# A change to a kernel

A Trainium2 kernel in raw Bass. Each change is traced through the code before it is run; then its result is given, and at the end why.

## The inputs

From the reference program:

~~~python
D_MODEL = 1024
BATCH = 1
SEQ = 256
DEPTH = 2
GRID_W = 64
CTX_LEN = 256
EPS = 1e-6
N_MOD = 6
HEAD_DIM = 64
N_Q_HEADS = 8
N_KV_HEADS = 2
Q_PER_KV = N_Q_HEADS // N_KV_HEADS
WINDOW = 128
ATTN_BLOCK = 128
BAND = 3 * ATTN_BLOCK
ROPE_BASE = 10000.0
FNET_GROUPS = 4
FNET_GROUP_DIM = 128
FNET_WIDTH = FNET_GROUPS * FNET_GROUP_DIM
HYENA_WIDTH = 512
HYENA_ORDER = 2
SHORT_CONV = 3
FILTER_EMB = 33
FILTER_BANDS = (FILTER_EMB - 1) // 2
FILTER_HIDDEN = 64
DECAY_TARGET = 1e-2
FAST_DECAY_PCT = 0.3
SLOW_DECAY_PCT = 1.5
ATTN_WIDTH = N_Q_HEADS * HEAD_DIM
KV_WIDTH = N_KV_HEADS * HEAD_DIM
N_BRANCHES = 3
Q_OFF = 0
K_OFF = Q_OFF + ATTN_WIDTH
V_OFF = K_OFF + KV_WIDTH
F_OFF = V_OFF + KV_WIDTH
H_OFF = F_OFF + FNET_WIDTH
G_OFF = H_OFF + (HYENA_ORDER + 1) * HYENA_WIDTH
IN_WIDTH = G_OFF + N_BRANCHES * D_MODEL
N_EXPERTS = 16
N_GROUPS = 4
EXPERTS_PER_GROUP = N_EXPERTS // N_GROUPS
TOP_K = 2
EXPERT_FF = 1024
EXPERT_BLOCK = 128
~~~

The reference program's inputs, by name, type and shape:

~~~text
x: float32 [1, 256, 1024]
c: float32 [1, 1024]
ctx: float32 [1, 256, 1024]
c_ctx: float32 [1024]
w_mod: float32 [2, 1024, 6144]
b_mod: float32 [2, 6144]
norm_mix: float32 [2, 1024]
norm_ffn: float32 [2, 1024]
w_in: float32 [2, 1024, 5888]
attn_sink: float32 [2, 8]
conv_w: float32 [2, 3, 1536]
conv_b: float32 [2, 1536]
filt_w1: float32 [2, 33, 64]
filt_b1: float32 [2, 64]
filt_freq: float32 [2, 64]
filt_w2: float32 [2, 64, 64]
filt_b2: float32 [2, 64]
filt_w3: float32 [2, 64, 2048]
hyena_bias: float32 [2, 2, 512]
w_branch_attn: float32 [2, 512, 1024]
w_branch_fnet: float32 [2, 512, 1024]
w_branch_hyena: float32 [2, 512, 1024]
w_out: float32 [2, 1024, 1024]
w_router: float32 [1024, 16]
b_router: float32 [16]
w_exp_gate: float32 [2, 16, 1024, 1024]
w_exp_up: float32 [2, 16, 1024, 1024]
w_exp_down: float32 [2, 16, 1024, 1024]
norm_final: float32 [1024]
~~~

## The kernel

This version passes the check below. Parts that the changes do not touch are left out, as marked.

~~~python
from contextlib import ExitStack
import numpy as np
import concourse.bass as bass
from concourse import mybir
F32 = mybir.dt.float32
F32R = mybir.dt.float32r
I32 = mybir.dt.int32
ALU = mybir.AluOpType
ACT = mybir.ActivationFunctionType
AX = mybir.AxisListType
P = 128
D = 1024
# ... lines 13 to 26 left out
MOD_BANK = 7
# ... lines 28 to 86 left out
    S = list(range(len(T) // 2))
# ... lines 88 to 227 left out
def hybrid_kernel(nc, A, out):
# ... lines 229 to 275 left out
    with ctx:
# ... lines 277 to 280 left out
        bank = [ctx.enter_context(nc.psum_tensor(f"bank{i}", [P, 512], F32)) for i in range(8)]
# ... lines 282 to 365 left out
        place = [mixed[:, at:at + 512].rearrange("p (t n) -> p t n", t=4) for at in (0, 3072)]
# ... lines 367 to 415 left out
        idx_over = sb("idx_over", [P, 2], I32)
        tok_no = sb("tok_no", [P, 4])
# ... lines 418 to 496 left out
        placed = sem("placed")
        second_mm = sem("second_mm")
        second_idx = sem("second_idx")
# ... lines 500 to 734 left out
        def _(pool):
# ... lines 736 to 786 left out
            pool.wait_ge(mod_stored, 64)
            for seq, loaded in ((0, ab_loaded), (1, ab_second)):
                pool.dma_start(A_bc[:, seq, :], mod_dram[0, seq, 1, :].partition_broadcast(P)).then_inc(loaded, 16)
                pool.dma_start(B_bc[:, seq, :], mod_dram[0, seq, 0, :].partition_broadcast(P)).then_inc(loaded, 16)
            def add_bias(l):
                pool.wait_ge(spec_loaded, 16 * (l + 1))
                for o in range(2):
                    bias = A["hyena_bias"][l, o].partition_broadcast(P).unsqueeze(1).broadcast_to([P, 2, HY])
                    pool.dma_start(spectra[:, o, 0:2, :], bias, accum_op=ALU.add).then_inc(bias_added, 16)
            def store_spectra(l):
                for o in range(2):
                    pool.wait_ge(dve_took, TAKEN[("fk", l, o, 3)])
                    pool.dma_start(spec_dram[l, :, o * 4 * HY:(o + 1) * 4 * HY],
                                   made_spectra[l][:, o, :, :].rearrange("p b n -> p (b n)")).then_inc(spec_stored[o], 16)
            pool.dma_start(const[:, K_HY:], const_rows[:, K_HY:]).then_inc(const_rest, 16)
            store_spectra(0)
            for l in range(DEPTH):
                T = tokens_of(l)
                Lb = NE * l
                pool.wait_ge(mm_done, DONE[("hT", l, 0, 3, 1)])
                pool.dma_start(four_d[:, 0:2 * P], A["k_four"][:, 1024:1280]).then_inc(four_loaded, 16)
                pool.dma_start(four, four_rows).then_inc(four_loaded, 16)
                pool.wait_ge(conv_done, 3 * (T_BEFORE[l] + len(T)))
                for o in range(2):
                    pool.wait_ge(spec_stored[o], 16 * (l + 1))
                pool.dma_start(spectra.rearrange("p o b n -> p (o b n)"), spec_dram[l]).then_inc(spec_loaded, 16)
                g1 = UNITS_BEFORE[l + 2] // KB
                pool.wait_ge(mm_done, DONE[("qT", l, T[-1])])
                if l == 0:
                    for u in range(KB, KB + 2):
                        load_unit(u)
                    pool.wait_ge(mm_done, DONE[("fy", l, len(T) // 2 - 1, 3)])
                    bias_rows(1)
                    for u in range(KB + 2, 2 * KB + 1):
                        load_unit(u)
                        if u == KB + 3:
                            add_bias(l)
                    pool.wait_ge(mod_bias_loaded, 16 * sum(BIAS_LOADS[:2]))
                else:
                    load_unit(5 * KB)
                    add_bias(l)
                pool.wait_ge(mm_done, DONE[("pv", l, T[-1], NH // NKV - 1)])
                bias_rows(2 if l == 0 else 5)
                if l == 0:
                    store_group(1)
                    pool.wait_ge(mm_done, DONE[("c", l, 1, 0, 0)])
                    load_unit(2 * KB + 1)
                pool.wait_ge(y_ready, 2 * (T_BEFORE[l] + len(T)))
                pool.wait_ge(mm_done, DONE[("c", l, 1, len(T) // 2 - 1, 0)])
                if l:
                    pool.dma_start(G_bc, rows_of(l, 2)).then_inc(g_loaded, 16)
                store_at = {27: 2, 35: 3}
                for u in range(2 * KB + 2 if l == 0 else 5 * KB + 1, UNITS_BEFORE[l + 2]):
                    load_unit(u)
                    if u in store_at:
                        store_group(store_at[u])
                    if u - 1 in store_at:
                        g = store_at[u - 1]
                        pool.wait_ge(mod_stored, 64 * (g + 1))
                        bias_rows(g + 1)
                        if g == 3:
                            pool.dma_start(G_bc, rows_of(l, 2)).then_inc(g_loaded, 16)
                pool.wait_ge(mm_done, DONE[("g", l, 2, 1, T[-1])])
                x_src = A["x"][0] if l == 0 else x_dram
                pool.dma_start(x[:, 0:2, :], x_src.rearrange("(t p) n -> p t n", p=P)).then_inc(x_loaded, 16)
                if len(T) > 2:
                    pool.dma_start(x[:, 2:4, :], A["ctx"][0].rearrange("(t p) n -> p t n", p=P)).then_inc(x_loaded, 16)
                store_group(g1 - 1)
                pool.wait_ge(mod_stored, 64 * g1)
                pool.dma_start(B_bc, rows_of(l, 3)).then_inc(ab_loaded, 16)
                pool.dma_start(A_bc, rows_of(l, 4)).then_inc(ab_loaded, 16)
                for k, tb in enumerate(T):
                    if k == len(T) - 1:
                        pool.wait_ge(dve_took, TAKEN[("o", l, 1, T[-1])])
                        pool.dma_start(G_bc, rows_of(l, 5)).then_inc(g_loaded, 16)
                    pool.wait_ge(rows_ready, ROWS_AT[l, 1] + k + 1)
# ... lines 863 to 872 stand in the diff
                for tb in T:
                    for i2 in range(2):
                        pool.indirect_dma_start(row_tok_of[l][:, :], bass.IndirectOffsetOnAxis(ap=idx_tok[:, i2, tb:tb + 1], axis=0),
                                                tok_id[:, tb:tb + 1], None).then_inc(scattered, 16)
                pool.wait_ge(scattered, 16 * 2 * (T_BEFORE[l] + len(T)))
                m_over = NE * OVER_BLOCKS[l]
                first_rows = row_tok_of[l][0:P * NE, :].rearrange("(p m) o -> p (m o)", p=P)
                over_rows = row_tok_of[l][P * NE:P * (NE + m_over), :].rearrange("(p m) o -> p (m o)", p=P)
                pool.dma_start(idx_exp[:, :], first_rows).then_inc(idx_loaded, 16)
                pool.wait_ge(idx_loaded, 16 * (l + 1))
                pool.wait_ge(weighed, 2 * l + 2)
                ys_rows = ys_dram.rearrange("(p m) n -> p m n", p=P)
                ys_beyond = ys_over[l].rearrange("(p m) n -> p m n", p=P)
                if l + 1 == DEPTH:
                    nc.gpsimd.memset(ys[:, 1, :], 0.0).then_inc(zero_rows, 1)
                    pool.wait_ge(zero_rows, 1)
                    pool.dma_start(ys_rows[:, NE - 1, :], ys[:, 1, :]).then_inc(zero_rows_stored, 16)
                for e in range(2, NE + 2 if l + 1 < DEPTH else NE + 1):
                    if e < NE:
                        pool.wait_ge(xt_mm, 2 * (Lb + e - 1))
                        pool.indirect_dma_start(xs[:, e % 2, :], None, h2_of[l][:, :],
                                                bass.IndirectOffsetOnAxis(ap=idx_exp[:, e:e + 1], axis=0))\
                            .then_inc(xs_loaded[e % 2], 16)
                    if e == 2 and l + 1 < DEPTH:
                        for dst, src in filter_weights(l + 1):
                            pool.dma_start(dst, src).then_inc(filt_loaded[l + 1], 16)
                        for dst, src in tap_weights(l + 1):
                            pool.dma_start(dst, src).then_inc(taps_loaded[l + 1], 16)
                    if e == NE + 1:
                        pool.wait_ge(w_used, ready_at(NE - 1, 7) + l * PER_LAYER)
                        pool.dma_start(B_bc[:, 0, :], mod_dram[l + 1, 0, 0, :].partition_broadcast(P)).then_inc(ab_loaded, 16)
                        pool.dma_start(A_bc[:, 0, :], mod_dram[l + 1, 0, 1, :].partition_broadcast(P)).then_inc(ab_loaded, 16)
                    pool.wait_ge(ys_took, 2 * (Lb + e - 1))
                    pool.dma_start(ys_rows[:, e - 2, :], ys[:, e % 2, :]).then_inc(ys_stored[e % 2], 16)
                o = over[l]
                def gather_end(done):
                    for k, tb in enumerate(T):
                        for i2, got in ((0, end_a), (1, end_b)):
                            pool.indirect_dma_start(got[:, k, :], None, ys_dram[:, :],
                                                    bass.IndirectOffsetOnAxis(ap=idx_tok[:, i2, tb:tb + 1], axis=0),
                                                    bounds_check=P * NE - 1, oob_is_err=False)\
                                .then_inc(o["got"] if done else got_loaded[k], 16)
                    if done:
                        pool.wait_ge(o["got"], 32 * len(T))
                        for k, tb in enumerate(T):
                            for i2, got in ((0, end_a), (1, end_b)):
                                pool.indirect_dma_start(got[:, k, :], None, ys_over[l][:, :],
                                                        bass.IndirectOffsetOnAxis(ap=idx_beyond[:, i2, tb:tb + 1], axis=0),
                                                        bounds_check=P * m_over - 1, oob_is_err=False)\
                                    .then_inc(o["got"], 16)
                        pool.wait_ge(o["got"], 64 * len(T))
                if l + 1 == DEPTH:
                    pool.wait_ge(zero_rows_stored, 16)
                    pool.wait_ge(lo_done, (l + 1) * PER_LAYER - 4)
                    pool.wait_ge(w_used, (l + 1) * PER_LAYER - 4)
                    pool.wait_ge(ys_stored[1], 8 * (Lb + NE) - 16)
                    pool.wait_ge(ys_stored[0], 8 * (Lb + NE))
                    gather_end(False)
                pool.wait_ge(dve_took, TAKEN[("tot", l)])
                busiest = pool.value_load(most[0:1, 0:1], min_val=0, max_val=512)
                with pool.If(busiest > P):
                    if l + 1 == DEPTH:
                        for k in range(len(T)):
                            pool.wait_ge(got_loaded[k], 32 * (l + 1))
                    nc.gpsimd.tensor_tensor(pace, pace, pace, ALU.subtract).then_inc(o["pace"], 1)
                    with pool.Fori(0, OVER_BLOCKS[l]) as b:
                        with pool.Fori(0, NE) as e:
                            k = pool.snap(b * NE + e)
                            pool.dma_start(idx_over[:, 0:1], over_rows[:, bass.ds(k, 1)]).then_inc(o["idx"], 16)
                            pool.wait_ge(o["idx"], k * 16 + 16)
                            pool.wait_ge(o["pace"], k * 2 + 1)
                            nc.gpsimd.tensor_tensor(pace, pace, pace, ALU.subtract).then_inc(o["pace"], 1)
                            pool.indirect_dma_start(xs[:, 0, :], None, h2_of[l][:, :],
                                                    bass.IndirectOffsetOnAxis(ap=idx_over[:, 0:1], axis=0))\
                                .then_inc(o["xs"], 16)
                            pool.wait_ge(o["ys"], k + 1)
# ... lines 949 to 1386 left out
        def _(dve):
# ... lines 1388 to 1400 left out
            def modulation(g):
# ... lines 1402 to 1408 left out
                ins = TT(rows, bank[MOD_BANK][:, :], rows, ALU.add)
# ... lines 1410 to 1533 left out
            link(nc.vector.tensor_copy(tok_no[:, :], tok_id[:, :]))
# ... lines 1535 to 1612 left out
            for l in range(DEPTH):
# ... lines 1614 to 1839 left out
                rest, low = low, split_low(("o", l, 1))
                for tb in T:
                    if nt == 2:
                        next(rest)
                    for half in range(2):
                        low_parts(l, tb, half, ("mT", l, tb, half), mT_lo, mT_high, 2 * T_BEFORE[l] + 2 * tb + half + 1)
                    if nt == 4:
                        next(low)
                for _ in low:
                    pass
                dve.wait_ge(g_loaded, 16 * (2 * l + 1))
                dve.wait_ge(x_loaded, (64, 80)[l])
                for k, tb in enumerate(T):
                    for n in range(2):
                        b = take(("o", l, n, tb))
                        link(TT(out_tmp, b[:, :], G_bc[:, tb // 2, n * CH:(n + 1) * CH], ALU.mult))
                        xt = x[:, tb, n * CH:(n + 1) * CH]
                        TT(xt, xt, out_tmp, ALU.add).then_inc(dve_took, 1)
                        dve.wait_ge(dve_took, took[0])
                    inverse_rms(2 * l + 1, k, 1, k)
                    if k == 0:
                        dve.wait_ge(ab_loaded, 32 * (2 * l + 2))
                    modulated(h2row[k], k, tb)
                w16 = nt * NE
                def r(i):
                    return rt[:, i, 0:w16]
                def r4(i):
                    return r(i).rearrange("p (q i) -> p q i", i=4)
                def r16(i):
                    return r(i).rearrange("p (t e) -> p t e", e=NE)
                first4 = const[:, K_EXP:K_EXP + 4]
                before = rt[:, 15, 0:16]
                link(TT(before.rearrange("p (j i) -> p j i", j=4), first4.unsqueeze(2).broadcast_to([P, 4, 4]),
                        first4.unsqueeze(1).broadcast_to([P, 4, 4]), ALU.is_lt))
                Wb = l * PER_LAYER
                def low(e, p):
                    pos = position(e, p)
                    dve.wait_ge(hi_done, ready_at(e, p) + Wb)
                    TT(w_lo[:, pos % N_SPLIT, :], raw(pos % N_RAW), w_hi[:, pos % N_SPLIT, :].bitcast(F32),
                       ALU.subtract).then_inc(lo_done, 1)
                low(0, 0)
                dve.wait_ge(aff_ready, l + 1)
                def ranked(val, k, at, best, out):
                    wins = rt[:, at:at + 4, :].rearrange("p a b -> p (a b)")[:, 0:16 * k]
                    w44 = wins.rearrange("p (q j i) -> p q j i", j=4, i=4)
                    ups = rt4[:, 1:5, :].rearrange("p a b -> p (a b)")[:, 0:4 * k].rearrange("p (q i) -> p q i", i=4)
                    downs = rt[:, 14, 0:4 * k].rearrange("p (q i) -> p q i", i=4)
                    link(TT(w44, val.unsqueeze(3).broadcast_to([P, k, 4, 4]), val.unsqueeze(2).broadcast_to([P, k, 4, 4]),
                            ALU.is_ge))
                    link(TT(wins.rearrange("p (q m) -> p q m", m=16), wins.rearrange("p (q m) -> p q m", m=16),
                            before.unsqueeze(1).broadcast_to([P, k, 16]), ALU.mult))
                    link(nc.vector.tensor_reduce(ups, w44.rearrange("p q j i -> p q i j"), AX.X, ALU.add))
                    link(nc.vector.tensor_reduce(downs, w44, AX.X, ALU.add))
                    link(TT(ups, ups, downs, ALU.subtract))
                    link(nc.vector.scalar_tensor_tensor(out=out, in0=ups, scalar=float(3 - best),
                                                        in1=first4.unsqueeze(1).broadcast_to([P, k, 4]), op0=ALU.add,
                                                        op1=ALU.is_lt))
                link(TT(r16(1), r16(0), br_bc[:, :].unsqueeze(1).broadcast_to([P, nt, NE]), ALU.add))
                ranked(r4(1), nt * 4, 2, 2, r4(7))
                link(TT(r(8), r(1), r(7), ALU.mult))
                gs = rt4[:, 0, 0:nt * 4]
                link(nc.vector.tensor_reduce(gs, r4(8), AX.X, ALU.add))
                ranked(gs.rearrange("p (t g) -> p t g", g=4), nt, 2, 1,
                       rt4[:, 6, 0:nt * 4].rearrange("p (t g) -> p t g", g=4))
                TT(r4(9), r4(7), rt4[:, 6, 0:nt * 4].unsqueeze(2).broadcast_to([P, nt * 4, 4]), ALU.mult)\
                    .then_inc(sel_ready, 1)
                b = take(("slots", l))
                nc.vector.tensor_scalar(slot_no, b[:, 0:P], 1.0, None, ALU.add).then_inc(dve_took, 1)
                dve.wait_ge(dve_took, took[0])
                dve.wait_ge(sel_ready, l + 1)
                b = take(("cnt", l))
                nc.vector.tensor_copy(r(11), b[:, 0:w16]).then_inc(dve_took, 1)
                dve.wait_ge(dve_took, took[0])
                for e in range(2):
                    link(nc.vector.scalar_tensor_tensor(out=rt1[:, 5 + e, 0:nt], in0=r16(11)[:, :, e], scalar=1.0,
                                                        in1=r16(9)[:, :, e], op0=ALU.add, op1=ALU.mult))
# ... lines 1916 to 1924 stand in the diff
                link(nc.vector.scalar_tensor_tensor(out=r(12), in0=r(11), scalar=float(NE),
                                                    in1=const[:, K_EXP:K_EXP + w16], op0=ALU.mult, op1=ALU.add))
                if OVER_BLOCKS[l] > 1:
                    link(nc.vector.tensor_scalar(r(13), r(11), float(-P), 0.0, ALU.add, ALU.max))
                    link(nc.vector.scalar_tensor_tensor(out=r(12), in0=r(13), scalar=float(m_over - NE), in1=r(12),
                                                        op0=ALU.mult, op1=ALU.add))
                for blk in range(2, OVER_BLOCKS[l] + 1):
                    link(nc.vector.tensor_scalar(r(13), r(11), float(blk * P), float(NE - P * m_over), ALU.is_ge,
                                                 ALU.mult))
                    link(TT(r(12), r(12), r(13), ALU.add))
                link(nc.vector.scalar_tensor_tensor(out=r(12), in0=r(12), scalar=1.0, in1=r(9), op0=ALU.add,
                                                    op1=ALU.mult))
                link(nc.vector.tensor_reduce(rt1[:, 2, 0:nt], r16(12), AX.X, ALU.max))
                link(nc.vector.tensor_reduce(rt1[:, 3, 0:nt], r16(12), AX.X, ALU.add))
                link(TT(rt1[:, 3, 0:nt], rt1[:, 3, 0:nt], rt1[:, 2, 0:nt], ALU.subtract))
# ... lines 1940 to 1948 stand in the diff
                    link(nc.vector.tensor_reduce(rt1[:, 0, 0:nt], r16(10), AX.X, ALU.add))
                    link(nc.vector.reciprocal(rt1[:, 1, 0:nt], rt1[:, 0, 0:nt]))
                    link(TT(r16(10), r16(10), rt1[:, 1, 0:nt].unsqueeze(2).broadcast_to([P, nt, NE]), ALU.mult))
                    link(TT(r16(13), r16(12), rt1[:, 2, 0:nt].unsqueeze(2).broadcast_to([P, nt, NE]), ALU.is_equal))
                    yield
                    link(TT(r(14), r(9), r(13), ALU.subtract))
                    link(TT(r(13), r(13), r(10), ALU.mult))
                    link(TT(r(14), r(14), r(10), ALU.mult))
                    link(nc.vector.tensor_reduce(w_tok[:, 0, 0:nt], r16(13), AX.X, ALU.add))
                    link(nc.vector.tensor_reduce(w_tok[:, 1, 0:nt], r16(14), AX.X, ALU.add))
                    yield
                    if l + 1 == DEPTH:
                        link(nc.vector.scalar_tensor_tensor(out=rt1[:, 7, 0:nt], in0=r16(11)[:, :, NE - 1], scalar=1.0,
                                                            in1=r16(9)[:, :, NE - 1], op0=ALU.add, op1=ALU.mult))
                        dve.wait_ge(xt_mm, 2 * Lb + 2)
                        for b in range(2):
                            dve.wait_ge(h2_stored[b], 16 * (T_BEFORE[l] + len(T)) // 2)
                        for k in range(nt):
                            nc.vector.tensor_scalar(last_share[:, k, :], slot_no, rt1[:, 7, k:k + 1],
                                                    r16(10)[:, k, NE - 1:NE], ALU.is_equal, ALU.mult)\
                                .then_inc(last_shared, 1)
                    far = float(1 << 20)
                    for i2 in range(2):
                        link(nc.vector.tensor_scalar(rt1[:, 4, 0:nt], rt1[:, 2 + i2, 0:nt], P * NE + 0.5, far, ALU.is_lt,
                                                     ALU.mult))
                        nc.vector.scalar_tensor_tensor(out=idx_beyond[:, i2, 0:nt], in0=rt1[:, 2 + i2, 0:nt],
                                                       scalar=float(-P * NE - 1), in1=rt1[:, 4, 0:nt], op0=ALU.add,
                                                       op1=ALU.add).then_inc(weighed, 1)
                        dve.wait_ge(weighed, 2 * l + i2 + 1)
                    yield
                def low_next(e, p):
                    if isinstance(e, int) and e == NE - 1:
                        low(NE, 8 + p)
                    else:
                        low(e + 1, p)
                def gated(out, n, at=0):
                    if l + 1 < DEPTH:
                        return nc.vector.tensor_copy(out, bank[at + n][:, :])
                    return TT(out, bank[at + n][:, :], G_bc[:, 0, n * CH:(n + 1) * CH], ALU.mult)
                def take_ys(e, par):
                    dve.wait_ge(w_used, ready_at(e + 1, 11) + Wb)
                    if l + 1 == DEPTH and isinstance(e, int) and e == 1:
                        dve.wait_ge(zero_rows_stored, 16)
                    if not (isinstance(e, int) and e < 2):
                        dve.wait_ge(ys_stored[par], (e - par) * 8 + 8 * Lb)
                    for n in range(2):
                        gated(ys[:, par, n * CH:(n + 1) * CH], n, down_at(e)).then_inc(ys_took, 1)
                def hidden(e):
                    dve.wait_ge(silu_done, e * 2 + (2 * Lb + 2))
                    dve.wait_ge(w_used, ready_at(e, 7) + Wb)
                    if not (isinstance(e, int) and e + Lb == 0):
                        dve.wait_ge(ht_mm, e * 2 + 2 * Lb)
                    for n in range(2):
                        TT(hexp[:, n, :], bank[3 + 2 * n][:, :], silu[:, n, :], ALU.mult).then_inc(h_done, 1)
                def low_of(bk, hi, lo, half, par, made, out_sem, v):
                    dve.wait_ge(made, v)
                    part = slice(4 * half, 4 * half + 4)
                    TT(lo[:, par, part, :], bk[:, :].rearrange("p (k n) -> p k n", k=4),
                       hi[:, par, part, :].bitcast(F32), ALU.subtract).then_inc(out_sem, 1)
                def low_xs(e, par):
                    for half in range(2):
                        low_of(bank[turned_at(e) + half], xsT_hi, xsT_lo, half, par, xt_hi, xt_lo, e * 2 + (2 * Lb + half + 1))
                def low_h(e, par):
                    for half in range(2):
                        low_of(bank[6 + half], hexpT_hi, hexpT_lo, half, par, ht_hi, ht_lo, e * 2 + (2 * Lb + half + 1))
                def expert(e, par, beside=()):
                    for p in range(turns(e)):
                        if p + 2 < turns(e):
                            low(e, p + 2)
                        else:
                            low_next(e, p + 2 - turns(e))
                        for _ in beside:
                            break
                        if p == 1 and not (isinstance(e, int) and e < 2):
                            take_ys(e - 2, par)
                        if p == min(8, turns(e) - 1):
                            hidden(e)
# ... lines 2026 to 2097 left out
        def _(pe):
# ... lines 2099 to 2107 left out
            def mm(o, a, b, first, last):
                return nc.tensor.matmul(o, a, b, start=first, stop=last)
            def keep_busy(b, n):
                for _ in range(n):
                    mm(b[:, 0:2 * P], ident, dft[:, 0, 0:2, :].rearrange("p b m -> p (b m)"), True, True)
# ... lines 2113 to 2117 left out
            def modulation():
# ... lines 2119 to 2127 left out
                for j in range(4):
                    ins = nc.tensor.matmul(bank[MOD_BANK][32 * j:32 * (j + 1), :],
# ... lines 2130 to 2132 left out
            def sum_units(g):
# ... lines 2134 to 2136 left out
                for i, part in enumerate(unit_sums[g]):
                    by = picks[i] if n > 1 else ones[:, 0:2]
                    for j in range(4):
                        ins = nc.tensor.matmul(bank[MOD_BANK][32 * j:32 * j + 2, :], by, part[:, j * CH:(j + 1) * CH],
# ... lines 2141 to 2145 left out
            def taps(l, o):
                pe.wait_ge(hid_ready, l + 1)
                pe.wait_ge(taps_loaded[l], 48)
                for sign in (1, 0):
                    for tt in range(2):
                        b = begin("f3", l, o, sign, tt)
                        mm(b[:, :], hid[l][:, 3 - sign, tt * P:(tt + 1) * P], w3[l][:, o, :], True, True).then_inc(mm_done, 1)
            def tap_norm(l, o):
                pe.wait_ge(abs_ready, 4 * l + 2 * o + 2)
                b = begin("fn", l, o)
                for j in range(4):
                    for tt in range(2):
                        ins = mm(b[:, j:j + 1], filt_abs[l][o][1][:, tt, j * P:(j + 1) * P], ones[:, 0:1], tt == 0, tt == 1)
                ins.then_inc(mm_done, 1)
            def tap_spectra(l, o):
                for k, (blk, sign) in enumerate(((FR0, 0), (FR1, 0), (FI0, 1), (FI1, 1))):
                    if k == spread_at(l):
                        pe.wait_ge(norm_spread, 2 * l + o + 1)
                        b = begin("fr", l, o)
                        mm(b[:, :], ones, norm_at[l][o].rearrange("p j n -> p (j n)"), True, True).then_inc(mm_done, 1)
                    b = begin("fk", l, o, k)
                    for tt in range(2):
                        ins = mm(b[:, :], dft[:, tt, blk, :], filt_pm[l][o][:, sign, tt, :], tt == 0, tt == 1)
                    ins.then_inc(mm_done, 1)
            def filter_step(l, g):
                if g == 0:
# ... lines 2172 to 2175 left out
                    mm(b[0:64, 0:SEQ], w1[l], feats[l], True, True).then_inc(mm_done, 1)
                elif g == 1:
# ... lines 2178 to 2181 left out
                    mm(b[:, 0:SEQ], w2[l], hid[l][0:64, 2, :], True, True).then_inc(mm_done, 1)
# ... lines 2183 to 2192 left out
            mm(b[:, 0:3 * DEPTH], frows.rearrange("p h n -> p (h n)"), frow_id, True, True).then_inc(mm_done, 1)
# ... lines 2194 to 2199 left out
            for l in range(DEPTH):
# ... lines 2201 to 2207 left out
                def turn_row(p, k, tb, row):
                    for half in range(2):
                        b = begin("hT", l, p, tb, half)
                        if half == 0:
                            keep_busy(b, fill_of(p, k))
                            pe.wait_ge(rows_ready, ROWS_AT[l, p] + k + 1)
                        turn(b, row[:, half * 512:(half + 1) * 512], 4).then_inc(mm_done, 1)
                def part_products(b, lo, tb, key, q, last):
# ... lines 2216 to 2218 left out
                    for k in range(2):
# ... lines 2220 to 2223 left out
                        mm(b[:, 0:c], th, wh, kk == 0, False)
                        mm(b[:, 0:c], th, wl, False, False)
                        ins = mm(b[:, 0:c], tl, wh, False, kk == KB - 1)
# ... lines 2227 to 2230 left out
                def project(key, names, tbs, lo=hT_lo, ready=None, behind_first=()):
# ... lines 2232 to 2246 left out
                    for name, tb in zip(names, tbs):
                        b = begin(*name)
                        if tb == 0:
                            keep_busy(b, 3)
# ... lines 2251 to 2283 left out
                for s in range(nt // 2):
                    for g in range(5):
                        if g < 4:
                            b = begin("fp", l, s, g)
                            for tt in range(2):
                                ins = mm(b[:, 0:2 * FREQ].rearrange("p (c n) -> p c n", c=2),
# ... lines 2290 to 2293 left out
                        if g > 0:
# ... lines 2295 to 2297 left out
                            mm(b[:, 0:P], four_d[:, 0:P], cos[:, 0:P], True, False)
                            mm(b[:, 0:P], four_d[:, P:2 * P], sin[:, 0:P], False, True)
                            mm(b[:, P:SEQ], four_d[:, 0:P], cos[:, 1:FREQ], True, False)
                            mm(b[:, P:SEQ], four_d[:, 2 * P:3 * P], sin[:, 1:FREQ], False, True)\
# ... lines 2302 to 2307 left out
                for i in range(len(pairs) + 3):
                    if i < len(pairs):
# ... lines 2310 to 2312 left out
                        for g, b in enumerate(both):
                            rows = slice(g * HD, (g + 1) * HD)
                            mm(b[:, 0:keys.stop - keys.start], qT[rows, j, tb * P:(tb + 1) * P], kT[rows, keys],
# ... lines 2316 to 2337 left out
                def spectrum(o, s):
                    for blk in (FR0, FI0, FR1, FI1):
                        b = begin("u", l, o, s, blk)
                        if o and blk == FR0:
                            if nt == 2:
                                keep_busy(b, 8)
# ... lines 2344 to 2346 left out
                        mm(b[:, :], to_freq[:, blk, :], z[:, 2 * s + blk // 2, 0, :], True, True).then_inc(mm_done, 1)
                def halves(o, s):
                    for odd in (1, 0):
# ... lines 2350 to 2352 left out
                        for half in range(2):
                            k = 2 * odd + half
                            ins = mm(b[:, :], from_freq[:, k, :], Yspec[:, s, k, :], half == 0, half == 1)
# ... lines 2356 to 2374 left out
                for br in range(3):
                    if br == 0:
                        project(("g", l, 0, 1), [("g", l, 0, 1, tb) for tb in T], T, behind_first=[(turn_y, *h) for h in held])
                    for n in range(2) if br else ():
                        project(("g", l, br, n), [("g", l, br, n, tb) for tb in T], T)
                    pe.wait_ge(branch_low, 3 * l + br + 1)
                    for n in range(2):
                        banks = []
                        for q in range(4):
                            pe.wait_ge(split_lo, 4 * SPLIT_NO[("b", l, br)] + q + 1)
                            cols, _ = quarter(("b", l, br), q)
                            wh = m_hi[:, q, n * CH:(n + 1) * CH]
                            wl = m_lo[:, cols.start + n * CH:cols.start + (n + 1) * CH]
                            for k, tb in enumerate(T):
                                if q == 0:
                                    banks.append(begin("b", l, br, n, tb))
                                b = banks[k]
                                th, tl = (t[:, q, tb * P:(tb + 1) * P] for t in (branch_hi, branch_lo[br]))
                                mm(b[:, :], th, wh, q == 0, False)
                                mm(b[:, :], th, wl, False, False)
                                ins = mm(b[:, :], tl, wh, False, q == 3)
                                if q == 3:
                                    ins.then_inc(mm_done, 1)
                            if q < 3 and n == 1:
                                ins.then_inc(split_used, 1)
                            ride(l, br, "b", 4 * n + q)
                for k, tb in enumerate(T):
                    pe.wait_ge(merged_ready, 2 * T_BEFORE[l] + nt + k + 1)
                    for half in range(2):
                        b = begin("mT", l, tb, half)
                        turn(b, merged[:, tb, half * 512:(half + 1) * 512], 4).then_inc(mm_done, 1)
                def logits(tb):
                    b = begin("r", l, tb)
                    if tb in T[-2:]:
                        keep_busy(b, 2 if tb == T[-1] else 3 if l == 0 else 6)
                    pe.wait_ge(act_took, TAKEN[("hT", l, 1, tb, 1)])
                    for k in range(KB):
                        ins = mm(b[:, 0:NE], hT[:, k, tb * P:(tb + 1) * P], wr[:, k, :], k == 0, k == KB - 1)
                    ins.then_inc(mm_done, 1)
                for k in range(nt + 2):
                    if k < nt:
                        tb = T[k]
                        pe.wait_ge(dve_took, TAKEN[("mT", l, tb, 1)])
                        for n in range(2):
                            b = begin("o", l, n, tb)
                            for q in range(4):
                                pe.wait_ge(split_lo, 4 * SPLIT_NO[("o", l, n)] + q + 1)
                                part_products(b, mT_lo, tb, ("o", l, n), q, tb == T[-1])
                    if k >= 2:
                        logits(T[k - 2])
                    if 1 <= k <= nt:
                        turn_row(1, k - 1, T[k - 1], h2row[k - 1])
                b = begin("slots", l)
                mm(b[:, 0:P], ones, tri, True, True).then_inc(mm_done, 1)
                b = begin("cnt", l)
                keep_busy(b, 12 if nt == 4 else 10)
                pe.wait_ge(sel_ready, l + 1)
                sel = rt[:, 9, :]
                w16 = nt * NE
                for k in range(nt):
                    ins = mm(b[:, k * NE:w16], ones if k else tri, sel[:, 0:w16 - k * NE], k == 0, k == nt - 1)
                ins.then_inc(mm_done, 1)
                b = begin("tot", l)
                for k in range(nt):
                    ins = mm(b[:, 0:NE], ones, sel[:, k * NE:(k + 1) * NE], k == 0, k == nt - 1)
                ins.then_inc(mm_done, 1)
                for i in range(4):
                    old = [n for n in order[:DONE[("tot", l)]] if (DONE[n] - 1) % N_BANK == i][-1]
                    pe.wait_ge(act_took if taker[old] == "act" else dve_took, TAKEN[old])
                pe.wait_ge(mod_made, UNITS_BEFORE[l + 2] // KB)
                Wb = l * PER_LAYER
                def turn_xs(e, par):
                    if isinstance(e, int):
                        pe.wait_ge(xs_loaded[par], 16 * ((NE // 2 - 1 + par) * l + e // 2 + 1))
                    else:
                        pe.wait_ge(xs_loaded[par], (e - par) * 8 + 16 * ((NE // 2 - 1 + par) * l + 1))
                    at = turned_at(e)
                    if at:
                        pe.wait_ge(h_done, e * 2 + 2 * Lb)
                    for half in range(2):
# ... lines 2455 to 2467 stand in the diff
                        return
                    keep_busy(bank[2], 1)
                    pe.wait_ge(placed, 2 * l + 1)
                    for half in range(2):
                        if half:
                            pe.wait_ge(placed, 2 * l + 2)
                            for k in range(nt):
                                ins = mm(bank[MOD_BANK][:, 0:1], place[1][:, k, :], tok_no[:, k:k + 1], k == 0, k == nt - 1)
                            ins.then_inc(second_mm, 1)
                        for j in range(4):
                            for k in range(nt):
                                kk = 4 * half + j
                                ins = mm(bank[2 + half][:, j * P:(j + 1) * P], h2row[k][:, kk * P:(kk + 1) * P],
                                         place[0][:, k, :], k == 0, k == nt - 1)
                        ins.then_inc(xt_mm, 1)
                def product(bk, hi, lo, e, p, par):
                    pe.wait_ge(lo_done, ready_at(e, p) + Wb)
                    i = position(e, p) % N_SPLIT
                    for k in range(2):
                        kk = 2 * (p % 4) + k
                        first = p % 4 == 0 and k == 0
                        for n in range(2):
                            cols = slice(k * D + n * CH, k * D + (n + 1) * CH)
                            mm(bk[n][:, :], hi[:, par, kk, :], w_hi[:, i, cols], first, False)
                            mm(bk[n][:, :], hi[:, par, kk, :], w_lo[:, i, cols], False, False)
                        for n in range(2):
                            cols = slice(k * D + n * CH, k * D + (n + 1) * CH)
                            ins = mm(bk[n][:, :], lo[:, par, kk, :], w_hi[:, i, cols], False, p % 4 == 3 and k == 1)
                    ins.then_inc(w_used, 1)
                def gate_up(e, par):
                    pe.wait_ge(xt_lo, e * 2 + (2 * Lb + 2))
                    first, second = (isinstance(e, int) and e == k for k in range(2))
                    if second:
                        pe.wait_ge(silu_done, 2 * Lb + 2)
                    for p in range(8):
                        up = p // 4
                        if first and p == 5:
                            turn_xs(1, 1)
                        if second and p == 4:
                            turn_h(0)
                            turn_last()
                        product((bank[2 + up], bank[4 + up]), xsT_hi, xsT_lo, e, p, par)
                def down(e, par, part):
                    pe.wait_ge(ht_lo, e * 2 + (2 * Lb + 2))
                    at = down_at(e)
                    if at:
                        pe.wait_ge(h_done, 2 * (Lb + NE))
                    elif not (isinstance(e, int) and e + Lb == 0):
                        pe.wait_ge(ys_took, e * 2 + 2 * Lb)
                    if l + 1 == DEPTH and isinstance(e, int) and e == 0:
                        pe.wait_ge(last_kept, 1)
                    for p in (8 + 2 * part, 9 + 2 * part):
                        product((bank[at], bank[at + 1]), hexpT_hi, hexpT_lo, e + 1, p, par)
                def turn_h(e):
                    for half in range(2):
                        pe.wait_ge(h_done, e * 2 + (2 * Lb + half + 1))
                        if not (isinstance(e, int) and e == 0):
                            pe.wait_ge(ht_lo, e * 2 + (2 * Lb - 2 + half + 1))
                        turn(bank[6 + half], hexp[:, half, :], 4).then_inc(ht_mm, 1)
                def turn_last():
                    if l + 1 == DEPTH:
                        pe.wait_ge(last_shared, nt)
                        pe.wait_ge(xt_lo, 2 * Lb + 4)
                        for k in range(nt):
                            ins = turn(bank[0][:, k * P:(k + 1) * P], last_share[:, k, :], 1)
                        ins.then_inc(last_mm, 1)
                place_first()
                gate_up(0, 0)
                def expert(e, par, last=False):
                    gate_up(e, par)
                    down(e - 1, 1 - par, 0)
                    turn_h(e)
                    if not last:
                        turn_xs(e + 1, 1 - par)
                    elif l + 1 < DEPTH:
                        filter_step(l + 1, 0)
                    down(e - 1, 1 - par, 1)
# ... lines 2545 to 2559 left out
                with pe.If(busiest > P):
                    if l + 1 == DEPTH:
                        pe.wait_ge(ys_took, 2 * (Lb + NE))
                    with pe.Fori(0, OVER_BLOCKS[l] * NE) as k:
# ... lines 2564 to 2569 left out
                        for c in range(4):
                            for kk in range(KB):
                                t = mm(bank[2 + c][:, :], over_xT[:, kk, :], slot(c)[:, kk, :], kk == 0, kk == KB - 1)
# ... lines 2573 to 2578 left out
                        for n in range(2):
                            for kk in range(KB):
                                t = mm(bank[n][:, :], over_hT[:, kk, :], slot(4 + n)[:, kk, :], kk == 0, kk == KB - 1)
# ... lines 2582 to 2586 left out
                else:
                    for k in range(nt):
                        for n in range(2):
                            pe.wait_ge(ys_took, 2 * (Lb + NE) - 1 + n)
                            mm(bank[4 + 2 * k + n][:, :], last_turned[:, k, :], ys[:, 1, n * CH:(n + 1) * CH], True, True)\
# ... lines 2592 to 2676 left out
~~~

## The check

Each version is built for the chip and then run in the instruction-level simulator with its race detector on. The run must end, and the outputs must be finite and agree with the reference within bounds. A version can fail by a data race, a semaphore race, a deadlock, NaN or inf, wrong values, a read of memory that it has not written, or a refusal by the build. The simulator fills memory that was never written with NaN and refuses most reads of bytes that still belong to an earlier tile. The race detector takes semaphore waits and drains, with what follows from them, as order. Queue order serves between TensorE's matmuls and transposes, except in the row-tile case below; on another engine it does not order a compute instruction's write after an earlier compute instruction's read, whatever the distance. It also counts as data races, when nothing orders them, two engines on one PSUM bank and 32-partition quadrant, reads included; two matmuls from different row tiles of one tiling mode into one bank and quadrant; and two Pool instructions in which different Q7 cores both read or both write the same 16 partitions, the cores being counted from each operand's start partition. A wait on an engine's compute instruction covers its earlier compute instructions. Most reads of SBUF or PSUM bytes last written under another tensor's name are refused, padding included.

## Change 1, to the kernel above

~~~diff
--- before.py
+++ after.py
@@ -863,10 +863,11 @@
                     pool.dma_start(h2_of[l][tb * P:(tb + 1) * P, :], h2row[k]).then_inc(h2_stored[k % 2], 16)
                 for b in range(2):
                     pool.wait_ge(h2_stored[b], 16 * (T_BEFORE[l] + len(T)) // 2)
-                pool.wait_ge(second_idx, l + 1)
                 if first_fetched(l):
+                    pool.wait_ge(second_idx, 1)
                     pool.indirect_dma_start(hrow[:, 0, :], None, h2_of[l][:, :],
                                             bass.IndirectOffsetOnAxis(ap=idx_over[:, 1:2], axis=0)).then_inc(xs_loaded[0], 16)
+                pool.wait_ge(second_idx, l + 2)
                 pool.indirect_dma_start(xs[:, 1, :], None, h2_of[l][:, :],
                                         bass.IndirectOffsetOnAxis(ap=idx_over[:, 0:1], axis=0)).then_inc(xs_loaded[1], 16)
                 pool.wait_ge(idx_ready, 2 * l + 2)
@@ -1916,9 +1917,9 @@
                     TT(place[e][:, 0:nt, :], slot_no.unsqueeze(1).broadcast_to([P, nt, P]),
                        rt1[:, 5 + e, 0:nt].unsqueeze(2).broadcast_to([P, nt, P]), ALU.is_equal).then_inc(placed, 1)
                 if first_fetched(l):
-                    dve.wait_ge(second_mm, l + 1)
-                    nc.vector.tensor_copy(idx_over[:, 0:2], bank[MOD_BANK][:, 0:2]).then_inc(second_idx, 1)
-                    low(0, 1)
+                    for e in range(2):
+                        dve.wait_ge(second_mm, e + 1)
+                        nc.vector.tensor_copy(idx_over[:, 1 - e:2 - e], bank[MOD_BANK][:, 1 - e:2 - e]).then_inc(second_idx, 1)
                 b = take(("tot", l))
                 nc.vector.tensor_reduce(most[:, :], b[:, 0:NE], AX.X, ALU.max).then_inc(dve_took, 1)
                 m_over = NE * OVER_BLOCKS[l]
@@ -1940,9 +1941,9 @@
                 for i2 in range(2):
                     nc.vector.tensor_scalar(idx_tok[:, i2, 0:nt], rt1[:, 2 + i2, 0:nt], -1.0, None, ALU.add)\
                         .then_inc(idx_ready, 1)
+                low(0, 1)
                 if not first_fetched(l):
-                    low(0, 1)
-                    dve.wait_ge(second_mm, l + 1)
+                    dve.wait_ge(second_mm, l + 2)
                     nc.vector.tensor_copy(idx_over[:, 0:1], bank[MOD_BANK][:, 0:1]).then_inc(second_idx, 1)
                 def shares():
                     link(TT(r(10), r(0), r(9), ALU.mult))
@@ -2455,13 +2456,13 @@
                         turn(bank[at + half], xs[:, par, half * 512:(half + 1) * 512], 4).then_inc(xt_mm, 1)
                 def place_first():
                     if first_fetched(l):
-                        pe.wait_ge(placed, 2 * l + 2)
                         for e in range(2):
+                            pe.wait_ge(placed, 2 * l + e + 1)
                             for k in range(nt):
                                 ins = mm(bank[MOD_BANK][:, 1 - e:2 - e], place[e][:, k, :], tok_no[:, k:k + 1],
                                          k == 0, k == nt - 1)
-                        ins.then_inc(second_mm, 1)
-                        keep_busy(bank[2], 16)
+                            ins.then_inc(second_mm, 1)
+                        keep_busy(bank[2], 10)
                         pe.wait_ge(xs_loaded[0], 16)
                         for half in range(2):
                             turn(bank[2 + half], hrow[:, 0, half * 512:(half + 1) * 512], 4).then_inc(xt_mm, 1)
~~~

### Trace

1. The hunks, in order.
- Pool: `wait_ge(second_idx, l + 1)` is replaced by a wait for 1 before the `hrow` gather (reads `idx_over[:, 1:2]`) and a wait for `l + 2` before the `xs[:, 1, :]` gather (reads `idx_over[:, 0:1]`).
- DVE, `first_fetched` branch: the one copy of `bank[MOD_BANK][:, 0:2]` becomes two one-column copies, each behind `second_mm >= e + 1`, each adding 1 to `second_idx`. `low(0, 1)` leaves this branch.
- DVE, later: `low(0, 1)` runs for every layer after the `idx_ready` writes. The other branch waits for `second_mm >= l + 2`.
- PE `place_first`: the wait on `placed` moves into the `e` loop as `2 * l + e + 1`, `second_mm` is incremented once per `e`, and `keep_busy(bank[2], 16)` becomes 10. The bank concerned is `MOD_BANK = 7`.

2. Which layer takes the branch. The definition of `first_fetched` is left out. The unchanged `pe.wait_ge(xs_loaded[0], 16)` in that branch has no `l` term. The `turn_xs` count for `par = 0` is `16 * ((NE // 2 - 1) * l + e // 2 + 1)`: with NE = 16, layer 0 and e = 2 need 32, which is the `hrow` gather plus the gather for e = 2. Layer 0 ends at 8 gathers, 128. Layer 1, e = 2 needs 16 * 9 = 144, the first gather of that layer, so layer 1 has no `hrow` gather. The branch runs for l = 0 only, where `x_loaded` and the `cnt` filler show nt = 4 with the context tokens.

3. Counts of `second_mm`. Layer 0: e = 0 raises it to 1, e = 1 to 2. Layer 1: the single `ins.then_inc(second_mm, 1)` under `if half:` raises it to 3. DVE waits for 1 and 2 in layer 0 and for `l + 2` = 3 in layer 1. Each value has one producer, all on TensorE, so each wait names one instruction.

4. Counts of `second_idx`. Layer 0: the two copies give 1 and 2; layer 1 gives 3. Pool waits for 1 before the gather that reads column 1, which is the column the e = 0 copy writes (`idx_over[:, 1:2]`). It waits for `l + 2` = 2 before the gather that reads column 0, written by the e = 1 copy. Layer 1 waits for 3. The columns are disjoint 4-byte words in SBUF, so the `hrow` gather reading column 1 does not meet the copy that writes column 0. The counts agree with the producers.

5. Counts of `placed`. DVE adds 1 per `e` when it writes `place[e]`: values 1 and 2 in layer 0. PE waits for 1 before reading `place[0]` and for 2 before reading `place[1]`. Both reads of `place` follow their writes. `tok_no` is written once near the start of the DVE program, and a wait on a later DVE instruction covers it.

6. Bank 7 in layer 0, trip by trip. PE, e = 0: four matmuls `mm(bank[MOD_BANK][:, 1:2], place[0][:, k, :], tok_no[:, k:k + 1], ...)`, k = 0 to 3; the last one increments `second_mm` to 1. PE, e = 1: `pe.wait_ge(placed, 2)`, then four matmuls into `bank[MOD_BANK][:, 0:1]`. `place[e][:, k, :]` has 128 columns, so each output covers all 128 partitions, all four quadrants. DVE, e = 0: `dve.wait_ge(second_mm, 1)`, then `tensor_copy(idx_over[:, 1:2], bank[MOD_BANK][:, 1:2])`, a read of bank 7 on all 128 partitions.

7. Is the e = 0 copy ordered against the e = 1 matmuls? Two directions are possible.
- Copy after the matmuls: the copy waits only for `second_mm >= 1`, which the last e = 0 matmul gives. The e = 1 matmuls come later in the PE stream and raise the value to 2, so that wait does not cover them.
- Matmuls after the copy: their only wait is `placed >= 2`. That increment comes from the `TT(place[1]...)` instruction, which stands before the copy in the DVE program. A wait on a DVE instruction covers earlier ones, not later ones. No `pe.wait_ge(second_idx, ...)` or other wait stands between the two `e` trips; the loop body is printed whole in the diff.
Neither direction holds. The two accesses touch different columns, 1 and 0, but the Trainium skill, "PSUM — Partial Sum Buffer", states that two engines on the same bank and quadrant collide even at different addresses, and that guards must go by bank and quadrant. The check counts exactly this case as a data race. In the old code the single increment sat behind both groups, so the copy started after all eight matmuls. The finding: a TensorE write and a VectorE read of bank 7, all quadrants, with nothing between them.

8. The values, if no collision took place. The e = 1 group starts with `start=True`, which clears the written-bits of bank 7 but leaves the data, and the e = 0 group is complete by then. Column 1 keeps its sum. The second copy waits for 2, behind all e = 1 matmuls. The arithmetic adds no further fault.

9. The move of `low(0, 1)` in layer 0. It waits on `hi_done` and increments `lo_done`. Between the old place and the new one the printed DVE lines hold no other `lo_done` increment, so the order of `low(0, 0)` and `low(0, 1)` stays. Could the later position close a cycle? Before it DVE now waits on `take(("tot", l))`; the `tot` matmuls precede `place_first` on PE and do not need `lo_done`. The first consumer, `product` in `gate_up(0, 0)`, comes after `place_first` and simply waits longer. No cycle appears in the printed lines.

10. Cycle through the gathers. PE waits for `xs_loaded[0] >= 16` after both groups; the gather needs `second_idx >= 1`, which needs `second_mm >= 1`, already issued earlier on PE. The chain runs forward. `keep_busy(bank[2], 10)` writes filler that the following `turn` calls overwrite in TensorE queue order, so the count changes timing only.

11. Operands. The new copies are fp32 PSUM to int32 SBUF, one column, element-aligned, on VectorE, which may read PSUM. No allocation grows, so no build refusal follows from these lines.

12. Weighing. The semaphore counts of steps 3 to 5 agree, no deadlock shows, and the values would be right. The one fault is that of step 7: the copy out of `bank[MOD_BANK][:, 1:2]` and the matmuls into `bank[MOD_BANK][:, 0:1]` are unordered on every schedule, in layer 0 at the start of the expert stage. The forecast is that the race detector reports a PSUM bank conflict there.

Verdict before the run: it fails with a data race (chance of passing: 3 in 100).

### Result

The version failed with a data race.

~~~text
PsumBankConflict: PSUM bank conflict (core 0): DVE READ(bank7) and the earlier PE WRITE(bank7) both use PSUM bank 7, partitions 0-31, and nothing orders them: the earlier instruction is PE instruction #2269 and engine DVE is only synchronized with PE instructions through #2265.
Prior Instruction I-9526 :  PE Matmult out=[dt.float32@bank7_set:[[512, 128], [1, 1]]] in=[dt.float32@tok_no_set+3:[[4, 128], [1, 1]], dt.float32@mixed_set+3456:[[7168, 128], [1, 128]]] start_tensor_calc=False stop_tensor_calc=True tile_size=(128, 128) tile_position=(0, 0)  update:S[second_mm]++1
Current Instruction I-4806 : DVE TensorCopy wait:S[second_mm]>=1 out=[dt.int32@idx_over_set+1:[[2, 128], [1, 1]]] in=[dt.float32@bank7_set+1:[[512, 128], [1, 1]]]  update:S[second_idx]++1
~~~

## Trying a fix

Step 7 found this. PE #2269 reads `mixed_set+3456`, which is 3072 + 3 * 128, so `place[1]` with k = 3; DVE's `second_mm` >= 1 covers only through #2265. A repair must order the e = 1 matmuls after the first copy: PE waits for `second_idx` 1.

~~~diff
--- before.py
+++ after.py
@@ -2459,4 +2459,6 @@
                         for e in range(2):
                             pe.wait_ge(placed, 2 * l + e + 1)
+                            if e:
+                                pe.wait_ge(second_idx, 1)
                             for k in range(nt):
                                 ins = mm(bank[MOD_BANK][:, 1 - e:2 - e], place[e][:, k, :], tok_no[:, k:k + 1],
~~~

The first copy now completes before any e = 1 matmul touches bank 7, and the second copy still waits for `second_mm` 2. No cycle arises: that first copy needs only the e = 0 group. The later increments of both semaphores follow the waits. `turn_h(0)` reuses bank 7 behind `h_done`, which follows both copies on DVE. The remaining risk lies in left-out lines, such as ACT's use of `lo_done`, and looks small. Chance of passing: 90 in 100.

The patched version passed the check.

The run confirms the added wait on `second_idx`; the patched version was not run on a chip. It cures the fault and keeps the early `hrow` gather, but gives up the overlap of the first copy with the e = 1 matmuls. "The later increments of both semaphores follow the waits" fails for Pool's wait for 1: the second `second_idx` increment is safe there because it follows the first. "A repair must order the e = 1 matmuls after the first copy" is too strict: an e = 1 group written to another bank would also remove this conflict. The forecast marks ACT's lines as left out.

## Why change 1 failed

The deciding rule comes from the Trainium skill, "PSUM — Partial Sum Buffer": two engines on one bank and quadrant collide even at different columns. Before the change, the single `ins.then_inc(second_mm, 1)` behind both groups protected the copy. On a chip an overlap would raise a collision error and can corrupt the gather index read (not run).

The trace in hindsight. Step 7 decided it: it tested both directions of order on bank 7 and found neither. Step 2 inferred the left-out `first_fetched` from the `xs_loaded` counts; the message supports four token tiles (`tok_no_set+3`) and a first copy that waits for `second_mm >= 1`. Step 5 rested on left-out lines for the single write of `tok_no`. Step 9 relied on the left-out `take` and `ready_at`. The patched version keeps the counts of steps 3 to 5 and the moved `low(0, 1)`, and its run showed no fault in them.

To carry over. When a completion increment moves into a loop so that a reader of PSUM starts after the first matmul group, check whether the later groups write the same bank and quadrant. Different columns give no protection; the later group needs another bank or quadrant, or a wait must order it and the read, in either direction.
